# A change to a kernel

A Trainium2 kernel in raw Bass. Each change is traced through the code before it is run; then its result is given, and at the end why.

## The inputs

From the reference program:

~~~python
D_MODEL = 1024
BATCH = 1
SEQ = 256
DEPTH = 2
N_MEM = 256
HEAD_DIM = 64
MIX_WIDTH = D_MODEL
MEM_HEADS = 4
MEM_WIDTH = MEM_HEADS * HEAD_DIM
MAIN_WIDTH = MIX_WIDTH - MEM_WIDTH
SB_HEADS = MAIN_WIDTH // HEAD_DIM
CONV_WIDTH = 3
D_FF = -(-8 * D_MODEL // (3 * 256)) * 256
N_A_LAYERS = DEPTH // 2
N_B_LAYERS = DEPTH - N_A_LAYERS
BLOCK_Q = 128
EPS = 1e-6
CHUNK = 64
N_META = 16
Q_BLOCK = 128
N_MIXERS = 3
NEG_INF = -1e30
REL_BUCKETS = 32
REL_MAX_DIST = 128
REL_HEADS = 16
D_FF_2 = 2816
A_HEADS = 8
A_HD = 64
A_VD = 2 * A_HD
B_HEADS = 16
B_Q_RANK = 256
B_KV_RANK = 256
B_VD = 64
IDX_HEADS = 8
IDX_DIM = 64
TOPK_MAX = 256
C_Q_HEADS = 16
C_KV_HEADS = 2
C_GROUP = C_Q_HEADS // C_KV_HEADS
C_HD = 64
WINDOW = 128
WINDOW_CHUNKS = -(-WINDOW // CHUNK)
C_BEHIND = WINDOW_CHUNKS * CHUNK
_drawn_inputs = setup_inputs
def setup_inputs(seed=0):
    out = dict(first_inputs(seed))
    for name, value in second_inputs(seed + 1).items():
        if name != "x":
            out[name + "_2"] = value
    return out
def setup_inputs(seed=0):
    import zlib
    import numpy as np
    out = dict(_drawn_inputs(seed))
    spreads = {}
    factors = {'kv_norm': 2.742, 'mem_norm': 5.979, 'b_q_norm_2': 8.0}
    for name, (base, spread) in spreads.items():
        noise = np.random.default_rng([zlib.crc32(name.encode()), seed]).standard_normal(out[name].shape)
        drawn = base * np.exp(spread * noise) if base else spread * noise
        out[name] = __import__('jax').numpy.asarray(drawn.astype(out[name].dtype))
    for name, factor in factors.items():
        out[name] = (out[name] * factor).astype(out[name].dtype)
    return out
~~~

## The kernel

This version passes the check below. Parts that the changes do not touch are left out, as marked.

~~~python
from contextlib import ExitStack
import numpy as np
import concourse.bass as bass
from concourse import mybir
F32 = mybir.dt.float32
F32R = mybir.dt.float32r
ACT = mybir.ActivationFunctionType
ALU = mybir.AluOpType
AX = mybir.AxisListType
P = 128
D = 1024
KT = D // P
SEQ = 256
META = 16
TOK = META + SEQ
REAL = slice(META, TOK)
# ... lines 17 to 19 left out
HD = 64
# ... lines 21 to 28 left out
SLOT = 3 * KT * P
# ... lines 30 to 43 left out
G_CONV, G_LATENT, G_BQ = 104, 122, 126
# ... lines 45 to 47 left out
        self.name, self.count, self.dmas, self.size, self.first = name, count, dmas, size, None
# ... lines 49 to 73 left out
def two_blocks(nc, A, out):
    st, chunks = plan()
    ctx = ExitStack()
    def sb(name, shape, dt=F32, where=ctx):
        return where.enter_context(nc.sbuf_tensor(name, shape, dt))
    def sem(name):
        return ctx.enter_context(nc.semaphore(name))
    with ctx:
# ... lines 82 to 90 left out
        w_hi = [sb(f"w_hi{s}", [P, SLOT], F32R) for s in range(2)]
        w_lo = [sb(f"w_lo{s}", [P, SLOT], F32R) for s in range(2)]
        rstd, lnv, ssq, sq = sb("rstd", [P, TOK]), sb("lnv", [P, TOK]), sb("ssq", [P, TOK]), sb("sq", [P, 2, TOK])
        ident, ones, halves, tri = (sb(n, [P, P]) for n in ("ident", "ones", "halves", "tri"))
        eps, gains, small = sb("eps", [P, 1]), sb("gains", [P, P + KT]), sb("small", [P, 4])
# ... lines 96 to 98 left out
        with ExitStack() as one:
# ... lines 100 to 102 left out
            with ExitStack() as ph:
                act1_hi, act1_lo = sb("act1_hi", [P, FT, SEQ], F32R, ph), sb("act1_lo", [P, FT, SEQ], F32R, ph)
                gate1, up1 = sb("gate1", [P, 2, SEQ], F32, ph), sb("up1", [P, 2, SEQ], F32, ph)
            with ExitStack() as ph:
                xin, memin = sb("xin", [P, 2, D], F32, ph), sb("memin", [P, 2, D], F32, ph)
                metain = sb("metain", [META, D], F32, ph)
                vecs, vecs2 = sb("vecs", [P, P], F32, ph), sb("vecs2", [4, P], F32, ph)
            with ExitStack() as ph:
                qkv = sb("qkv", [P, 2, 3, SEQ], F32, ph)
                cu, cy = sb("cu", [P, 2, SEQ + 2], F32, ph), sb("cy", [P, 2, SEQ], F32, ph)
                vn, pm, ptm = sb("vn", [P, 2, P], F32, ph), sb("pm", [P, 4, MEM], F32, ph), sb("ptm", [P, 2, 2 * SEQ], F32, ph)
                nm1, sm1, rs1 = (sb(n, [P, 4], F32, ph) for n in ("nm1", "sm1", "rs1"))
                zm, sl = (sb(n, [P, 2, 384], F32, ph) for n in ("zm", "sl"))
                spl_hi, spl_lo = (sb(n, [P, 2, 384], F32R, ph) for n in ("spl_hi", "spl_lo"))
                tri_r, ones_r = (sb(n, [P, P], F32R, ph) for n in ("tri_r", "ones_r"))
                causal = sb("causal", [P, 384], F32, ph)
                row_sq = sb("row_sq", [P, 2, D], F32, ph)
                row_sums, row_sum = sb("row_sums", [P, 2, 2], F32, ph), sb("row_sum", [P, 2], F32, ph)
                diag = sb("diag", [P, 2, 2, P], F32, ph)
                rbT, brow = sb("rbT", [HEADS, 32], F32, ph), sb("brow", [HEADS, SPAN], F32, ph)
        bias = sb("bias", [P, HEADS, LOG])
        with ExitStack() as ph:
            act2_hi, act2_lo = sb("act2_hi", [P, FT, TOK], F32R, ph), sb("act2_lo", [P, FT, TOK], F32R, ph)
            gate2, up2 = sb("gate2", [P, 2, TOK], F32, ph), sb("up2", [P, 2, TOK], F32, ph)
        with ExitStack() as ph:
            aqkv = sb("aqkv", [P, 2, 3, TOK], F32, ph)
            asq, avn = sb("asq", [P, 2, TOK], F32, ph), sb("avn", [P, 3, P], F32, ph)
            al, apd = sb("al", [P, 2, LOG], F32, ph), sb("apd", [P, LOG], F32, ph)
            anm, asm, ars = (sb(n, [P, 3, 2], F32, ph) for n in ("anm", "asm", "ars"))
            apt, apt0 = sb("apt", [P, 384], F32, ph), sb("apt0", [P, TOK], F32, ph)
# ... lines 133 to 138 stand in the diff
            lq, rq = sb("lq", [P, 4], F32, ph), sb("rq", [P, 2, 4], F32, ph)
            bpt0 = sb("bpt0", [P, 2, SEQ], F32, ph)
            with ExitStack() as sub:
                ck, cks = (sb(n, [P, 2, TOK], F32, sub) for n in ("ck", "cks"))
                qi = sb("qi", [P, 4, SEQ], F32, sub)
# ... lines 144 to 147 left out
                ckn = sb("ckn", [P, 2, TOK], F32, sub)
# ... lines 149 to 158 left out
        bank = ctx.enter_context(nc.psum_tensor("bank", [P, 8, 512], F32))
# ... lines 160 to 172 left out
        weights_used, drained = sem("weights_used"), sem("drained")
# ... lines 174 to 186 left out
        y_full, y_hi_ready, y_ready = sem("y_full"), sem("y_hi_ready"), sem("y_ready")
# ... lines 188 to 192 left out
        s_tails, s_loga, s_probs = sem("s_tails"), sem("s_loga"), sem("s_probs")
        a_sq, a_sums, a_rms, a_qk, a_vt, a_v = (sem(n) for n in ("a_sq", "a_sums", "a_rms", "a_qk", "a_vt", "a_v"))
        a_logits, a_max, a_exp, a_pd, a_turned, a_pt = (sem(n) for n in ("a_logits", "a_max", "a_exp", "a_pd", "a_turned", "a_pt"))
        a_o, a_osq, a_osum, a_orms, a_oy = (sem(n) for n in ("a_o", "a_osq", "a_osum", "a_orms", "a_oy"))
# ... lines 197 to 202 stand in the diff
        b_sq, b_sums, b_rq, b_logits, b_max, b_exp = (sem(n) for n in ("b_sq", "b_sums", "b_rq", "b_logits", "b_max", "b_exp"))
        a_padded, b_padded = sem("a_padded"), sem("b_padded")
        b_p, b_turned, b_pt, b_o = (sem(n) for n in ("b_p", "b_turned", "b_pt", "b_o"))
        out_turned, out_a, out_v, stored = sem("out_turned"), sem("out_a"), sem("out_v"), sem("stored")
# ... lines 207 to 216 left out
        def width(c):
            return c.stop - c.start
# ... lines 219 to 222 left out
        def column(t, d):
            return t[:, d:d + 1] if isinstance(d, int) else t[:, bass.ds(d, 1)]
# ... lines 225 to 239 left out
        def stats_bank(e):
            if e == 0:
                return bank[:, 7, MEM:2 * MEM]
            return bank[:, {1: 3, 6: 6}.get(e, 7), 0:width(prep_cols[e])]
        def summed(e):
            return KT * (e - 2)
        class FeedForward:
            def __init__(self, n, cols, feeds, scale, hi, lo, gate, up, act_cols):
                self.n, self.cols, self.feeds, self.scale = n, cols, feeds, scale
                self.prep = feeds - 1
                self.hi, self.lo, self.gate, self.up, self.act_cols = hi, lo, gate, up, act_cols
# ... lines 251 to 262 left out
        INDEX_BANKS, VALUE_BANKS = (5, 6, 7, 3), (2, 4, 5, 6, 7, 2)
        out_banks = [(0, 1, 2, 3, 0, 1, 2, 3), (0, 1, 2, 4, 0, 1, 2, 4), (0, 1, 2, 6, 7, 1, 2, 6), (0, 1, 3, 4, 0, 1, 3, 4)]
        SHARED = ((3, 8), range(3, MT + 4))
        GATE, UP = slice(0, KT * P), slice(KT * P, 2 * KT * P)
# ... lines 267 to 274 stand in the diff
        def output_piece(n):
            return slice(D - LAST * P, D) if n else slice(0, D - LAST * P)
        def turned_output(n, t):
            if n:
# ... lines 279 to 286 left out
        def _(sp):
            def tiles(w, lo=0, hi=None):
                w = w if hi is None else w[:, lo:hi]
# ... lines 290 to 360 left out
            def load_bias(i):
                for col, q0, rows in ((COL_A, META, P), (COL_B, META + P, P), (COL_M, 0, META)):
                    windows = bass.AP(skewed.tensor, TOK - 1 - q0, [[HEADS * SPAN - 1, rows], [SPAN, HEADS], [1, width(col)]])
                    sp.dma_start(bias[0:rows, bass.ds(2 * i, 2), col], windows[:, bass.ds(2 * i, 2), :]).then_inc(bias_in, 16)
# ... lines 365 to 408 left out
        def _(gp):
# ... lines 410 to 468 left out
            def split_uv():
                gp.wait_ge(uv_hi_ready, 1)
                gp.tensor_tensor(uv_lo[:, :, :, :], uv[:, :, :, :], uv_hi[:, :, :, :].bitcast(F32), ALU.subtract).then_inc(uv_ready, 1)
# ... lines 472 to 484 left out
            gp.tensor_tensor(w_lo[1][:, n:2 * n], raw[1][:, n:2 * n], w_hi[1][:, n:2 * n].bitcast(F32),
                             ALU.subtract).then_inc(second_rest[1], 1)
# ... lines 487 to 496 left out
            def feed_forward(f):
                with gp.Fori(0, FT // 2) as i:
                    for s in range(2):
# ... lines 500 to 502 left out
                        gp.wait_ge(drained, f.ups.first + c + 1)
                        gp.tensor_tensor(up, gate, up, ALU.mult).then_inc(act_full, 1)
                        gp.wait_ge(act_hi_ready, f.acts + c + 1)
                        gp.tensor_tensor(tile(f.lo, c, f.act_cols), up, tile(f.hi, c, f.act_cols).bitcast(F32),
                                         ALU.subtract).then_inc(act_ready, 1)
# ... lines 508 to 559 left out
            gp.tensor_tensor(w_lo[g % 2][:, 0:n], raw[g % 2][:, 0:n], w_hi[g % 2][:, 0:n].bitcast(F32), ALU.subtract).then_inc(wo2_tile, 1)
# ... lines 561 to 568 left out
            def add_squares(c):
                gp.wait_ge(drained, st["uq"].first + c + 1)
                gp.tensor_tensor(qs[:, c % 2, 0:4:2, :], qs[:, c % 2, 0:4:2, :], qs[:, c % 2, 1:4:2, :], ALU.add).then_inc(b_sq, 1)
            gp.wait_ge(i_ckn_hi, 1)
            gp.tensor_tensor(ckn_lo[:, :, :], ckn[:, :, :], ckn_hi[:, :, :].bitcast(F32), ALU.subtract).then_inc(i_ckn_lo, 1)
            gp.wait_ge(rest_ready, st["uq"].first + 1)
            split(st["uq"].first + 1, 0, st["uq"].size).then_inc(rest_ready, 1)
            for c in range(2):
# ... lines 577 to 582 stand in the diff
                    ins = gp.tensor_tensor(bias[:, 2 * c:2 * c + 2, col], bias[:, 2 * c:2 * c + 2, col], across(score[:, col], 2), ALU.add)
                ins.then_inc(i_masked, 1)
                if c == 1:
                    split(st["uq"].first + 3, 0, st["uq"].size).then_inc(rest_ready, 1)
# ... lines 587 to 595 left out
        def _(act):
# ... lines 597 to 603 left out
            def split(stage, pair, s):
# ... lines 605 to 611 left out
                act.activation(w_hi[slot][:, 0:stage.size], raw[slot][:, 0:stage.size], ACT.Copy).then_inc(head_ready, 1)
            def split_gate_and_up(ups, pair, s, g, slot):
# ... lines 614 to 618 left out
                act.activation(w_hi[slot][:, GATE], raw[slot][:, GATE], ACT.Copy).then_inc(gate_head, 1)
                act.wait_ge(landed[slot], landed_at(ups, pair, s))
                act.wait_ge(weights_used, g - 1)
                act.activation(w_hi[slot][:, UP], raw[slot][:, UP], ACT.Copy).then_inc(head_ready, 1)
# ... lines 623 to 638 left out
            def inverse_rms(e):
                c = prep_cols[e]
                act.wait_ge(stats_done, e + 1)
                act.activation(lnv[:, c], stats_bank(e), ACT.Ln, bias=eps[:, 0:1], scale=1.0 / D).then_inc(ln_done, 1)
                act.wait_ge(ln_done, e + 1)
                act.activation(rstd_m[:, c] if e == 0 else rstd[:, c], lnv[:, c], ACT.Exp, scale=-0.5).then_inc(rstd_ready, 1)
            def y_head(n, d, c, src):
                act.activation(y_hi[:, d, c], src, ACT.Copy).then_inc(y_hi_ready, 1)
            def tile_ahead(stage):
# ... lines 648 to 650 left out
                act.activation(w_hi[g % 2][:, AHEAD], raw[g % 2][:, 0:KT * P], ACT.Copy).then_inc(tile_head, 1)
# ... lines 652 to 655 left out
            def first_tile_head(c, q, signal):
                t = slice(q * KT * P, (q + 1) * KT * P)
                act.wait_ge(first_in[c][q], 16)
                act.activation(w_hi[c][:, t], raw[c][:, t], ACT.Copy).then_inc(signal, 1)
# ... lines 660 to 688 left out
            def values_turned(n):
                act.wait_ge(v_turned, n + 1)
                act.activation(vn[:, :, :], bank[:, 6, 0:2 * P].rearrange("p (a b) -> p a b", b=P), ACT.Copy).then_inc(v_ready, 1)
            def mem_chain(u, split_next=None):
# ... lines 693 to 701 left out
                act.activation(ptm[:, :, :], bank[:, 6:8, :], ACT.Copy).then_inc(m_pt, 1)
            def split_first_tile(g):
                act.wait_ge(landed[g % 2], chunks.landed[g])
                act.wait_ge(weights_used, g - 1)
                act.activation(w_hi[g % 2][:, 0:KT * P], raw[g % 2][:, 0:KT * P], ACT.Copy).then_inc(stick_head, 1)
            def split_others(g):
                t = slice(KT * P, place(g)[0].size)
                act.activation(w_hi[g % 2][:, t], raw[g % 2][:, t], ACT.Copy).then_inc(head_ready, 1)
# ... lines 710 to 718 left out
            def pair_end(n, d):
                act.wait_ge(o_done, n + 1)
                act.activation(y_hi[:, d, REAL], bank[:, 3, 0:SEQ], ACT.Copy).then_inc(y_hi_ready, 1)
            def first_mixers(layer):
                m = st[f"mem{layer}"]
                for c in range(2 + MT):
# ... lines 725 to 739 left out
                    else:
                        act.wait_ge(y_full, c - 1)
                        act.activation(y_hi[:, c - 2, REAL], cy[:, c % 2, :], ACT.Copy).then_inc(y_hi_ready, 1)
                if not layer:
                    tile_ahead(st["wo0"])
            def diff_mixer():
                first = st["diff"].first
                def head_of_output(b):
                    act.wait_ge(a_oy, b + 1)
                    act.activation(y_hi[:, b, :], oy[:, :], ACT.Copy).then_inc(y_hi_ready, 1)
                def output_tile_head(q, signal):
# ... lines 751 to 753 left out
                    act.activation(w_hi[g % 2][:, t], raw[g % 2][:, t], ACT.Copy).then_inc(signal, 1)
                for i in range(10):
                    h, b = i - 1, i - 2
                    if 0 <= h < 8:
                        act.wait_ge(a_sums, h + 1)
                        settle(act.activation(qk_norms, qk_norms, ACT.Ln, bias=eps[:, 0:1], scale=1.0 / HD))
                        act.activation(qk_norms, qk_norms, ACT.Exp, scale=-0.5).then_inc(a_rms, 1)
# ... lines 761 to 764 left out
                    if b >= 0:
                        act.wait_ge(a_turned, b + 1)
                        act.activation(apt[:, :], bank[:, 3, 0:384], ACT.Copy)
                        act.activation(apt0[0:META, :], bank[0:META, 4, 0:TOK], ACT.Copy).then_inc(a_pt, 1)
# ... lines 769 to 774 left out
                    if 0 <= h < 8:
# ... lines 776 to 779 left out
                        act.activation(avn[:, 1:3, :], bank[:, 4, P:3 * P].rearrange("p (a b) -> p a b", b=P), ACT.Copy).then_inc(a_v, 1)
# ... lines 781 to 789 left out
                    if b >= 0:
                        act.wait_ge(a_osum, b + 1)
                        settle(act.activation(oln[:, :], bank[:, 3, 0:TOK], ACT.Ln, bias=eps[:, 0:1], scale=1.0 / P))
                        act.activation(oln[:, :], oln[:, :], ACT.Exp, scale=-0.5).then_inc(a_orms, 1)
# ... lines 794 to 798 left out
            def index():
                win, uqi = st["win"].first, st["uqi"].first
                act.wait_ge(drained, win + 1)
# ... lines 802 to 804 left out
                settle(act.activation(rcq[:, 0:SEQ], bank[:, 6, 0:SEQ], ACT.Ln, bias=eps[:, 0:1], scale=1.0 / 256))
                act.activation(rcq[:, 0:SEQ], rcq[:, 0:SEQ], ACT.Exp, scale=-0.5).then_inc(i_rcq, 1)
                act.wait_ge(i_cq, 1)
                act.activation(cq_hi[:, :, :], cq[:, :, :], ACT.Copy).then_inc(i_cq_hi, 1)
                act.wait_ge(drained, win + 2)
# ... lines 810 to 813 left out
                act.activation(rkd[:, :], bank[:, 7, 0:TOK], ACT.Ln, bias=eps[:, 0:1], scale=1.0 / HD)
                settle(act.activation(rck[:, :], bank[:, 5, 0:TOK], ACT.Ln, bias=eps[:, 0:1], scale=1.0 / 256))
                act.activation(rkd[:, :], rkd[:, :], ACT.Exp, scale=-0.5)
                act.activation(rck[:, :], rck[:, :], ACT.Exp, scale=-0.5).then_inc(i_rms, 1)
                split_ahead(uqi)
                act.wait_ge(i_ckn, 1)
                act.activation(ckn_hi[:, :, :], ckn[:, :, :], ACT.Copy).then_inc(i_ckn_hi, 1)
                for h in range(8):
                    if h == 2:
# ... lines 823 to 828 stand in the diff
                    act.activation(rel[:, h % 2, :], bank[:, INDEX_BANKS[h % 4], 0:LOGB], ACT.Relu, scale=HD ** -0.5).then_inc(i_rel, 1)
            def values(n):
                act.wait_ge(i_vb, n + 1)
                if n == 0:
                    act.wait_ge(b_padded, 1)
                k, half = width(KEY_TILES[n // 2]), n % 2
                act.activation(vb[0:k, n // 2, half * 512:(half + 1) * 512], bank[0:k, VALUE_BANKS[n], :], ACT.Copy).then_inc(i_vb_out, 1)
            def pick_mixer():
                index()
                first = st["uq"].first
                banks = bank[:, 0:2, :].rearrange("p a (b q) -> p (a b) q", q=SEQ)
                values(0)
# ... lines 841 to 847 stand in the diff
                    if i == 0:
                        for n in (1, 2):
                            values(n)
                    if i >= 4:
                        act.wait_ge(b_o, i - 3)
                        act.activation(y_hi[:, i - 4, REAL], bank[:, 2, HD:HD + SEQ], ACT.Copy).then_inc(y_hi_ready, 1)
                    if 1 <= i < 9:
                        act.wait_ge(b_sums, i)
                        settle(act.activation(lq[:, :], bank[:, 5, 384:388], ACT.Ln, bias=eps[:, 0:1], scale=1.0 / 256))
                        act.activation(rq[:, (i - 1) % 2, :], lq[:, :], ACT.Exp, scale=-0.5).then_inc(b_rq, 1)
# ... lines 858 to 862 left out
                    if 2 <= i < 10:
                        c = i - 2
                        act.wait_ge(b_max, c + 1)
                        for t, col in enumerate((COL_A, COL_B)):
                            for e in range(2):
                                p = bl[:, c % 3, e, col]
# ... lines 869 to 871 left out
                    if i >= 3:
                        act.wait_ge(b_turned, i - 2)
                        act.activation(bpt[:, :, :], bank[:, 5:7, 0:384], ACT.Copy)
                        act.activation(bpt0[0:META, :, :], bank[0:META, 7, :].rearrange("p (e q) -> p e q", e=2), ACT.Copy).then_inc(b_pt, 1)
# ... lines 876 to 879 left out
                act.activation(y_hi[:, 7, REAL], bank[:, 2, HD:HD + SEQ], ACT.Copy).then_inc(y_hi_ready, 1)
            def second_tile(stage):
                g, t = stage.first + 2, slice(KT * P, 2 * KT * P)
                act.wait_ge(weights_used, g - 1)
                act.activation(w_hi[g % 2][:, t], raw[g % 2][:, t], ACT.Copy).then_inc(head_ready, 1)
            def out_projection(n):
                stage, e, c, _ = outs[n]
                for i in range(4):
# ... lines 888 to 892 left out
                    act.wait_ge(drained, stage.first + i + 1)
# ... lines 894 to 899 left out
            def prepare_input(d, s):
# ... lines 901 to 903 left out
                act.activation(gated_sq[:, s, :], src, ACT.Square, scale=column(gains, G_FINAL + d)).then_inc(sq_ready, 1)
                act.activation(tile(xg_hi, d, REAL), src, ACT.Copy, scale=column(gains, G_REBASE + d)).then_inc(xg_hi_ready, 1)
            def input_rms():
                act.wait_ge(stats_done, 6)
                act.activation(lnv[:, REAL], stats_bank(5), ACT.Ln, bias=eps[:, 0:1], scale=1.0 / D).then_inc(ln_done, 1)
                act.wait_ge(ln_done, 6)
                act.activation(final_rstd[:, REAL], lnv[:, REAL], ACT.Exp, scale=-0.5).then_inc(rstd_ready, 1)
                act.wait_ge(input_ready, 1)
                act.activation(lnv[:, :], input_ssq, ACT.Ln, bias=eps[:, 0:1], scale=1.0 / D).then_inc(ln_done, 1)
                act.wait_ge(ln_done, 7)
                act.activation(rstd[:, :], lnv[:, :], ACT.Exp, scale=-0.5).then_inc(rstd_ready, 1)
            def feed_forward(f):
# ... lines 916 to 922 left out
                def split_halves():
# ... lines 924 to 926 left out
                    for q, signal in enumerate((half_head, head_ready)):
                        act.activation(w_hi[slot][:, q * n:(q + 1) * n], raw[slot][:, q * n:(q + 1) * n], ACT.Copy).then_inc(signal, 1)
                def up(c, s, split_next=None, split_last=None):
# ... lines 930 to 935 left out
                    act.activation(tile(f.hi, c, f.act_cols), f.up[:, s, f.act_cols], ACT.Copy).then_inc(act_hi_ready, 1)
# ... lines 937 to 946 left out
                if f.n == 4:
                    act.wait_ge(uv_in, 32)
                    act.activation(uv_hi[:, :, :, :], uv[:, :, :, :], ACT.Copy).then_inc(uv_hi_ready, 1)
# ... lines 950 to 955 left out
                def down(d, s):
                    if f.feeds < PREPS:
                        act.wait_ge(drained, downs.first + d + 1)
# ... lines 959 to 987 left out
            for n in range(2):
                act.wait_ge(out_turned, n + 1)
                act.activation(ot[:, 0, output_piece(n)], turned_output(n, 0), ACT.Copy).then_inc(out_a, 1)
        @block.vector
        def _(v):
# ... lines 993 to 997 left out
            def split(stage, pair, s):
# ... lines 999 to 1004 left out
                v.tensor_tensor(w_lo[slot][:, 0:n], raw[slot][:, 0:n], w_hi[slot][:, 0:n].bitcast(F32), ALU.subtract).then_inc(rest_ready, 1)
            def split_gate(ups, pair, s):
                slot = (ups.first + s) % 2
                v.wait_ge(gate_head, ups.acts + 2 * pair + s + 1)
                v.tensor_tensor(w_lo[slot][:, GATE], raw[slot][:, GATE], w_hi[slot][:, GATE].bitcast(F32), ALU.subtract).then_inc(gate_rest, 1)
            def split_up(ups, pair, s):
                slot = (ups.first + s) % 2
                v.wait_ge(head_ready, ups.first + 2 * pair + s + 1)
                v.tensor_tensor(w_lo[slot][:, UP], raw[slot][:, UP], w_hi[slot][:, UP].bitcast(F32), ALU.subtract).then_inc(rest_ready, 1)
# ... lines 1014 to 1024 left out
            def tile_ahead(n):
                slot = (outs[n][0].first + 2) % 2
                v.wait_ge(tile_head, (3, 4, 6, 7)[n])
                v.tensor_tensor(w_lo[slot][:, AHEAD], raw[slot][:, 0:KT * P], w_hi[slot][:, AHEAD].bitcast(F32),
                                ALU.subtract).then_inc(tile_rest, 1)
            def first_tile_of(g):
                t = slice(0, KT * P)
                v.wait_ge(head_ready, g + 1)
                v.tensor_tensor(w_lo[g % 2][:, t], raw[g % 2][:, t], w_hi[g % 2][:, t].bitcast(F32), ALU.subtract).then_inc(tile_rest, 1)
            v.wait_ge(vecs_turned, 1)
            v.tensor_copy(gains[:, 0:G_FIRST], bank[:, 7, 0:G_FIRST]).then_inc(gains_ready, 1)
            v.wait_ge(gains_ready, 1)
            first_tile = slice(0, KT * P)
            def split_first_tile(g):
                v.wait_ge(tile_head, g + 1)
                v.tensor_tensor(w_lo[g][:, first_tile], raw[g][:, first_tile], w_hi[g][:, first_tile].bitcast(F32),
                                ALU.subtract).then_inc(tile_rest, 1)
# ... lines 1042 to 1055 left out
            v.tensor_tensor(w_lo[0][:, second_tile_of], raw[0][:, second_tile_of], w_hi[0][:, second_tile_of].bitcast(F32),
                            ALU.subtract).then_inc(second_rest[0], 1)
# ... lines 1058 to 1063 left out
            v.tensor_tensor(w_lo[0][:, third_tile], raw[0][:, third_tile], w_hi[0][:, third_tile].bitcast(F32),
                            ALU.subtract).then_inc(rest_ready, 1)
# ... lines 1066 to 1088 left out
            def take(stage, u, p, to, src, factor, scale=None):
# ... lines 1090 to 1097 left out
                ins.then_inc(parts_read if p < 2 else drained, 1)
# ... lines 1099 to 1110 left out
            def stick_chain(u, take):
# ... lines 1112 to 1121 left out
                v.tensor_tensor(spl_lo[:, :, :], soft_tail, spl_hi[:, :, :].bitcast(F32), ALU.subtract).then_inc(s_soft_lo, 1)
                take(1)
                v.wait_ge(s_tails, u + 1)
                v.tensor_tensor(zm[:, :, :], zm[:, :, :], bank[:, 6:8, 0:384], ALU.subtract).then_inc(s_loga, 1)
                take(2)
            def pair_end(y_n, d):
                v.wait_ge(y_hi_ready, y_n + 1)
                v.tensor_tensor(y_lo[:, d, REAL], bank[:, 3, 0:SEQ], y_hi[:, d, REAL].bitcast(F32), ALU.subtract).then_inc(y_ready, 1)
# ... lines 1130 to 1138 left out
            def first_mixers(layer, e):
# ... lines 1140 to 1144 left out
                def take_part(u, p):
                    if u < 2:
                        factor, scale = (rstd_m[:, :], None) if p < 2 else (rstd[:, REAL], HD ** -0.5)
# ... lines 1148 to 1159 left out
                for c in range(2 + MT):
# ... lines 1161 to 1177 left out
                    else:
                        v.wait_ge(drained, m.first + c + 1)
# ... lines 1180 to 1184 left out
                        v.tensor_tensor(y_lo[:, c - 2, REAL], cy[:, c % 2, :], y_hi[:, c - 2, REAL].bitcast(F32), ALU.subtract).then_inc(y_ready, 1)
# ... lines 1186 to 1188 left out
            def diff_mixer():
# ... lines 1190 to 1199 left out
                def rest_of_output(b):
                    v.wait_ge(y_hi_ready, 2 * KT + b + 1)
                    v.tensor_tensor(y_lo[:, b, :], oy[:, :], y_hi[:, b, :].bitcast(F32), ALU.subtract).then_inc(y_ready, 1)
                for i in range(10):
# ... lines 1204 to 1212 left out
                    if 0 <= h < 8:
# ... lines 1214 to 1223 left out
                        if h == 7:
                            g, t = st["wo2"].first + 1, slice(KT * P, 2 * KT * P)
                            v.wait_ge(head_ready, g + 1)
                            v.tensor_tensor(w_lo[g % 2][:, t], raw[g % 2][:, t], w_hi[g % 2][:, t].bitcast(F32), ALU.subtract).then_inc(rest_ready, 1)
# ... lines 1228 to 1250 left out
            def index():
# ... lines 1252 to 1256 left out
                v.tensor_tensor(cq[:, :, :], bank[:, 3:5, 0:SEQ], across(rstd[:, REAL], 2), ALU.mult).then_inc(drained, 1)
# ... lines 1258 to 1264 left out
                v.tensor_tensor(cq_lo[:, :, :], cq[:, :, :], cq_hi[:, :, :].bitcast(F32), ALU.subtract).then_inc(i_cq_ready, 1)
# ... lines 1266 to 1269 left out
                v.tensor_tensor(ck[:, :, :], bank[:, 0:2, 0:TOK], across(rstd[:, :], 2), ALU.mult).then_inc(drained, 1)
                split_ahead(win + 1)
                v.wait_ge(weights_used, uqi + 1)
                v.tensor_copy(qi[:, :, :], bank[:, 3:5, :].rearrange("p a (b q) -> p (a b) q", q=SEQ)).then_inc(drained, 1)
# ... lines 1274 to 1301 left out
            def pick_mixer():
                index()
                first = st["uq"].first
                tiles = [(t, col, e) for t, col in enumerate((COL_A, COL_B)) for e in range(2)]
                def logits(c):
# ... lines 1307 to 1310 left out
                    for t, col, e in tiles:
                        ins = v.scalar_tensor_tensor(out=bl[:, c % 3, e, col], in0=bank[:, logit_bank(c) + e, col],
                                                     scalar=rq[:, c % 2, 2 * e + t:2 * e + t + 1], in1=bias[:, 2 * c + e, col], op0=ALU.mult, op1=ALU.add)
                    settle(ins)
                    for t, col in enumerate((COL_A, COL_B)):
                        ins = v.tensor_reduce(bnm[:, c % 2, t, :], bl[:, c % 3, :, col], AX.X, ALU.max, negate=True)
                    ins.then_inc(b_max, 1)
                def probs(c):
                    v.wait_ge(b_exp, c + 1)
                    settle(v.reciprocal(brs[:, c % 2, :, :], bsm[:, c % 2, :, :]))
# ... lines 1321 to 1327 stand in the diff
                        v.wait_ge(y_hi_ready, 3 * KT + i - 3)
                        v.tensor_tensor(y_lo[:, i - 4, REAL], bank[:, 2, HD:HD + SEQ], y_hi[:, i - 4, REAL].bitcast(F32),
                                        ALU.subtract).then_inc(y_ready, 1)
                    if i < 9:
# ... lines 1332 to 1340 left out
            def add_to_x(d, b, c, scale):
                return v.scalar_tensor_tensor(out=tile(x, d, c), in0=bank[:, b, 0:width(c)], scalar=scale, in1=tile(x, d, c),
                                              op0=ALU.mult, op1=ALU.add)
            def second_tile(n):
# ... lines 1345 to 1347 left out
                v.tensor_tensor(w_lo[g % 2][:, t], raw[g % 2][:, t], w_hi[g % 2][:, t].bitcast(F32), ALU.subtract).then_inc(rest_ready, 1)
            def out_projection(n):
                stage, e, c, _ = outs[n]
                for i in range(4):
                    v.wait_ge(weights_used, stage.first + i + 1)
                    add_to_x(2 * i, out_banks[n][2 * i], c, 1.0)
                    add_to_x(2 * i + 1, out_banks[n][2 * i + 1], c, 1.0).then_inc(drained, 1)
# ... lines 1355 to 1376 left out
            def feed_forward(f, before_last=None):
# ... lines 1378 to 1389 left out
                def split_halves():
                    slot, half = downs.first % 2, F // 2
                    for q, (there, count, signal) in enumerate(((half_head, f.n + 1, half_rest), (head_ready, downs.first + 1, rest_ready))):
                        t = slice(q * half, (q + 1) * half)
                        v.wait_ge(there, count)
                        v.tensor_tensor(w_lo[slot][:, t], raw[slot][:, t], w_hi[slot][:, t].bitcast(F32), ALU.subtract).then_inc(signal, 1)
                def up(c, s, first, split_next, gate_next=None):
# ... lines 1397 to 1402 left out
                    v.tensor_tensor(f.up[:, s, f.act_cols], bank[:, 2 * s + 1, 0:n], rstd[:, f.cols], ALU.mult).then_inc(drained, 1)
# ... lines 1404 to 1429 left out
                def down(d, s, next_weights=None):
                    v.wait_ge(weights_used, downs.first + d + 1)
                    add_to_x(d, 4 + s, f.cols, f.scale).then_inc(drained, 1)
# ... lines 1433 to 1465 left out
        def _(pe):
            mm = pe.matmul
            def product(to, slot, at, moving, cols, order=range(KT), before=None, start=True, stop=True):
                hi, lo = moving
# ... lines 1470 to 1477 left out
            def heads_first(to, slot, at, moving, cols, order, before, lows_ready, start=True, stop=True):
                hi, lo = moving
# ... lines 1480 to 1494 left out
            def stats(e):
# ... lines 1496 to 1498 left out
                mm(stats_bank(e), lhsT=ones[:, :], rhs=ssq[:, c], start=True, stop=True).then_inc(stats_done, 1)
            def input_stats():
                pe.wait_ge(ssq_ready, summed(7))
                pe.wait_ge(rstd_ready, 5)
                mm(stats_bank(5), lhsT=ones[:, :], rhs=ssq[:, REAL], start=True, stop=True).then_inc(stats_done, 1)
                mm(stats_bank(6)[:, 0:META], lhsT=ones[:, :], rhs=meta_ssq, start=True, stop=True)
                mm(stats_bank(6)[:, REAL], lhsT=ones[:, :], rhs=gated_ssq, start=True, stop=True).then_inc(stats_done, 1)
# ... lines 1506 to 1545 left out
            def turn_values(g, q):
                pe.wait_ge(drained, g + 1)
# ... lines 1548 to 1550 left out
            def mem_steps(u, g, q, mixer, y_n):
                def scores():
                    pe.wait_ge(drained, g + 1)
# ... lines 1554 to 1604 left out
            def mixer_part(stage, u, p, moving, cols, before=None, tiles=range(KT)):
                g, n = stage.first + u, mixer_order(stage, u)
                heads = g == 0 and p == 2 or g == 2 and p == 0
                if g == 0 and p == 0:
                    to, lows = bank[:, 0, 0:width(cols)], lambda: pe.wait_ge(tile_rest, first_tiles(stage, 0))
                    pe.wait_ge(tile_head, 1)
                    heads_first(to, 0, 0, moving, cols, range(KT // 2), before, lows, stop=False)
                    product(to, 0, 0, moving, cols, range(KT // 2, KT), before, start=False).then_inc(parts, 1)
# ... lines 1613 to 1623 left out
                if p == 2:
                    if g:
                        pe.wait_ge(drained, g)
# ... lines 1627 to 1679 left out
            def diff_steps(h):
# ... lines 1681 to 1688 left out
                def turn_values():
                    pe.wait_ge(drained, st["diff"].first + h + 1)
# ... lines 1691 to 1713 left out
                def outputs():
# ... lines 1715 to 1719 left out
                    mm(bank[:, 5, META + P:TOK], lhsT=avn[:, 2, :], rhs=apt[:, SEQ:384], start=False, stop=True).then_inc(a_o, 1)
                def out_sums():
                    pe.wait_ge(a_osq, h + 1)
                    mm(bank[:, 3, 0:TOK], lhsT=ones[:, :], rhs=osq[:, :], start=True, stop=True).then_inc(a_osum, 1)
# ... lines 1724 to 1759 left out
            def index():
                win, uqi = st["win"].first, st["uqi"].first
                pe.wait_ge(rest_ready, win + 1)
                for p in range(3):
                    if p == 1:
                        pe.wait_ge(drained, win)
# ... lines 1766 to 1793 left out
                pe.wait_ge(drained, uqi + 1)
# ... lines 1795 to 1805 left out
            def values(n):
# ... lines 1807 to 1814 left out
                for i, (r, c, u) in enumerate([(r, c, u) for r in range(2) for c, u in ((ckn_hi, uv_hi), (ckn_lo, uv_hi), (ckn_hi, uv_lo))]):
                    ins = mm(bank[0:width(keys), VALUE_BANKS[n], :], lhsT=c[:, r, keys], rhs=u[:, r, h, :].rearrange("p h n -> p (h n)"),
                             start=i == 0, stop=i == 5)
                ins.then_inc(i_vb, 1)
            def latent_product(g, b, tiles=range(4)):
                for t in tiles:
                    to = bank[:, b + t // 2, (t % 2) * SEQ:(t % 2 + 1) * SEQ]
                    for k in range(2):
                        w = slice(k * 512 + t * P, k * 512 + (t + 1) * P)
                        mm(to, lhsT=w_hi[g % 2][:, w], rhs=cq_hi[:, k, :], start=k == 0, stop=False)
                        mm(to, lhsT=w_hi[g % 2][:, w], rhs=cq_lo[:, k, :], start=False, stop=False)
                        ins = mm(to, lhsT=w_lo[g % 2][:, w], rhs=cq_hi[:, k, :], start=False, stop=k == 1)
                return ins
            def pick_queries(c):
                g = st["uq"].first + c
                pe.wait_ge(rest_ready, g + 1)
                if c:
# ... lines 1832 to 1837 stand in the diff
                    if c < 2:
                        pe.wait_ge(i_rel, 8)
                        pe.wait_ge(i_kk, 1)
                        pe.wait_ge(i_vb_out, 2 * c + 3)
# ... lines 1842 to 1852 stand in the diff
                                    if c:
                                        pe.wait_ge(b_rq, c)
                                    pe.wait_ge(b_sq, c + 1)
                                    n = 2 * t + r
                                    sums = mm(bank[:, 5, 384 + n:385 + n], lhsT=qs[:, c % 2, n // 2 * 2, n % 2 * P:(n % 2 + 1) * P], rhs=ones[:, 0:1],
# ... lines 1858 to 1873 left out
                def outputs():
# ... lines 1875 to 1877 left out
                    for k, (cols, p) in enumerate(probs):
                        for e in range(2):
                            v = slice((2 * c + e) * HD, (2 * c + e + 1) * HD)
                            ins = mm(bank[half(e), 2, cols], lhsT=vb[:, k, v], rhs=p[:, e, :], start=k == 0, stop=k == 2)
                    ins.then_inc(b_o, 1)
                return logits, turn_probs, outputs
            def pick_mixer():
                index()
                steps = [pick_steps(c) for c in range(8)]
                LOGITS, TURN, OUTPUTS = range(3)
                for n in range(2, 6):
                    values(n)
                for i in range(1, 11):
# ... lines 1891 to 1896 stand in the diff
                        early(3, 0, range(4, 5))
                    else:
                        early(3, 1, range(4, 5))
                        early(3, 2, range(5))
# ... lines 1901 to 1914 left out
            def out_piece(n, i, q, order, before=None, **flags):
                stage, _, cols, _ = outs[n]
                at = AHEAD.start if (i, q) == (2, 0) else q * KT * P
                return product(bank[:, out_banks[n][2 * i + q], 0:width(cols)], (stage.first + i) % 2, at, (y_hi, y_lo), cols,
# ... lines 1919 to 1921 left out
            def early(n, p, places=range(EARLY)):
# ... lines 1923 to 1931 left out
                else:
                    pe.wait_ge(drained, outs[n][0].first)
# ... lines 1934 to 1938 left out
            def out_projection(n, *done):
                stage, _, _, order = outs[n]
                for i in range(4):
                    g = stage.first + i
                    for q in range(2):
                        if q == 1 or i != 2 or len(done) < 5:
                            pe.wait_ge(drained, max(g - 1, stage.first))
# ... lines 1946 to 1961 left out
            def feed_forward(f, before_last=None):
                ups, downs, n = f.ups, f.downs, width(f.cols)
                late = f.prep not in (6, 9)
                def up(c, s, before=None, between=None):
# ... lines 1966 to 1974 left out
                    pe.wait_ge(drained, ups.first + c - 1)
# ... lines 1976 to 2009 left out
                def down(d, s, before):
                    pe.wait_ge(drained, downs.first + d - 1)
                    product(bank[:, 4 + s, 0:n], (downs.first + s) % 2, 0, (f.hi, f.lo), f.act_cols, range(FT), before).then_inc(weights_used, 1)
# ... lines 2013 to 2020 left out
                pe.wait_ge(drained, downs.first)
# ... lines 2022 to 2046 left out
            def output(n):
                for i, d in enumerate(range(KT - LAST, KT) if n else range(KT - LAST)):
                    pe.wait_ge(drained, ffns[5].downs.first + d + 1)
# ... lines 2050 to 2067 left out
~~~

## The check

Each version is built for the chip and then run in the instruction-level simulator with its race detector on. The run must end, and the outputs must be finite and agree with the reference within bounds. A version can fail by a data race, a semaphore race, a deadlock, NaN or inf, wrong values, a read of memory that it has not written, or a refusal by the build. The simulator fills memory that was never written with NaN and refuses most reads of bytes that still belong to an earlier tile. The race detector takes semaphore waits and drains, with what follows from them, as order. Queue order serves between TensorE's matmuls and transposes, except in the row-tile case below; on another engine it does not order a compute instruction's write after an earlier compute instruction's read, whatever the distance. It also counts as data races, when nothing orders them, two engines on one PSUM bank and 32-partition quadrant, reads included; two matmuls from different row tiles of one tiling mode into one bank and quadrant; and two Pool instructions in which different Q7 cores both read or both write the same 16 partitions, the cores being counted from each operand's start partition. A wait on an engine's compute instruction covers its earlier compute instructions. Most reads of SBUF or PSUM bytes last written under another tensor's name are refused, padding included.

## Change 1, to the kernel above

~~~diff
--- before.py
+++ after.py
@@ -133,6 +133,7 @@
             osq, oln, oy = (sb(n, [P, TOK], F32, ph) for n in ("osq", "oln", "oy"))
         with ExitStack() as ph:
             kk = sb("kk", [P, 2, TOK], F32, ph)
+            kk_hi, kk_lo = sb("kk_hi", [P, 2, TOK], F32R, ph), sb("kk_lo", [P, 2, TOK], F32R, ph)
             cq_hi, cq_lo = sb("cq_hi", [P, 2, SEQ], F32R, ph), sb("cq_lo", [P, 2, SEQ], F32R, ph)
             kid, wi, top = sb("kid", [P, TOK], F32, ph), sb("wi", [P, 2, 8], F32, ph), sb("top", [P, 2, 8], F32, ph)
             rel, score, vb = sb("rel", [P, 2, LOGB], F32, ph), sb("score", [P, LOGB], F32, ph), sb("vb", [P, 3, D], F32, ph)
@@ -197,6 +198,7 @@
         i_cqs, i_cq_sum, i_rcq, i_cq, i_cq_hi, i_cq_ready = (sem(n) for n in ("i_cqs", "i_cq_sum", "i_rcq", "i_cq", "i_cq_hi", "i_cq_ready"))
         i_sq, i_sums, i_rms, i_ckn = (sem(n) for n in ("i_sq", "i_sums", "i_rms", "i_ckn"))
         i_ckn_hi, i_ckn_lo = sem("i_ckn_hi"), sem("i_ckn_lo")
+        i_kk_hi, i_kk_lo, b_q_lo = sem("i_kk_hi"), sem("i_kk_lo"), sem("b_q_lo")
         uv_hi_ready, uv_ready = sem("uv_hi_ready"), sem("uv_ready")
         i_kid, i_kk, i_wt, i_w, i_dot, i_rel, i_score = (sem(n) for n in ("i_kid", "i_kk", "i_wt", "i_w", "i_dot", "i_rel", "i_score"))
         i_vb, i_vb_out, i_mask, i_masked = sem("i_vb"), sem("i_vb_out"), sem("i_mask"), sem("i_masked")
@@ -267,8 +269,11 @@
         FEEDS = (0, 1, 3, 5)
         AHEAD = slice(2 * KT * P, 3 * KT * P)
         EARLY = 6
+        SPLIT_FROM = 2
         def queries(c):
             return raw[c % 2][:, 2 * KT * P:].rearrange("p (r q) -> p r q", q=SEQ)
+        def late_queries(c):
+            return [w[c % 2][:, 2 * KT * P:2 * KT * P + 4 * P].rearrange("p (r q) -> p r q", q=P) for w in (w_hi, w_lo)]
         def logit_bank(c):
             return 6 if c == 1 else 3
         LAST = 2
@@ -577,6 +582,8 @@
                 add_squares(c)
                 if c == 0:
                     split(st["uq"].first + 2, 0, st["uq"].size).then_inc(rest_ready, 1)
+            gp.wait_ge(i_kk_hi, 1)
+            gp.tensor_tensor(kk_lo[:, :, :], kk[:, :, :], kk_hi[:, :, :].bitcast(F32), ALU.subtract).then_inc(i_kk_lo, 1)
             gp.wait_ge(i_mask, 1)
             for c in range(1, 8):
                 for col in (COL_A, COL_B):
@@ -823,6 +830,9 @@
                         for r in range(2):
                             ins = act.activation(kk[:, r, :], ckn[:, r, :], ACT.Copy, scale=column(gains, G_BQ + r))
                         ins.then_inc(i_kk, 1)
+                        for r in range(2):
+                            ins = act.activation(kk_hi[:, r, :], ckn[:, r, :], ACT.Copy, scale=column(gains, G_BQ + r))
+                        ins.then_inc(i_kk_hi, 1)
                     act.wait_ge(i_dot, h + 1)
                     if h >= 2:
                         act.wait_ge(i_score, 2 * h - 2)
@@ -841,7 +851,11 @@
                 for i in range(11):
                     if i < 8:
                         act.wait_ge(weights_used, first + i + 1)
-                        act.activation(queries(i), banks, ACT.Copy)
+                        if i < SPLIT_FROM:
+                            act.activation(queries(i), banks, ACT.Copy)
+                        else:
+                            act.activation(queries(i)[:, :, 0:P], banks[:, :, 0:P], ACT.Copy)
+                            act.activation(late_queries(i)[0], banks[:, :, P:SEQ], ACT.Copy)
                         if i >= 2:
                             act.wait_ge(b_sums, i - 1)
                         act.activation(qs[:, i % 2, :, :], banks, ACT.Square).then_inc(drained, 1)
@@ -1321,7 +1335,14 @@
                     for t, col, e in tiles:
                         ins = v.tensor_scalar(bl[:, c % 3, e, col], bl[:, c % 3, e, col], brs[:, c % 2, t, e:e + 1], None, ALU.mult)
                     ins.then_inc(b_p, 1)
+                banks = bank[:, 0:2, :].rearrange("p a (b q) -> p (a b) q", q=SEQ)
+                def low_queries(c):
+                    hi, lo = late_queries(c)
+                    v.wait_ge(drained, first + c + 1)
+                    v.tensor_tensor(lo, banks[:, :, P:SEQ], hi.bitcast(F32), ALU.subtract).then_inc(b_q_lo, 1)
                 for i in range(1, 12):
+                    if SPLIT_FROM <= i < 8:
+                        low_queries(i)
                     if i == 11:
                         tile_ahead(3)
                     if i >= 4:
@@ -1832,6 +1853,8 @@
                     pe.wait_ge(drained, g)
                 else:
                     pe.wait_ge(drained, st["win"].first + 2)
+                if c > SPLIT_FROM:
+                    pe.wait_ge(b_q_lo, c - SPLIT_FROM)
                 latent_product(g, 0).then_inc(weights_used, 1)
             def pick_steps(c):
                 def logits():
@@ -1842,11 +1865,21 @@
                     else:
                         pe.wait_ge(b_max, c if c > 2 else 1)
                     pe.wait_ge(drained, st["uq"].first + c + 1)
+                    if c >= SPLIT_FROM:
+                        pe.wait_ge(i_kk_lo, 1)
+                        pe.wait_ge(b_q_lo, c - SPLIT_FROM + 1)
                     for e in range(2):
                         for t, col in enumerate((COL_A, COL_B)):
                             for r in range(2):
-                                ins = mm(bank[:, logit_bank(c) + e, col], lhsT=queries(c)[:, 2 * e + r, t * P:(t + 1) * P],
-                                         rhs=kk[:, r, 0:width(col)], start=r == 0, stop=r == 1)
+                                to = bank[:, logit_bank(c) + e, col]
+                                if t and c >= SPLIT_FROM:
+                                    hi, lo = (q[:, 2 * e + r, :] for q in late_queries(c))
+                                    mm(to, lhsT=hi, rhs=kk_hi[:, r, :], start=r == 0, stop=False)
+                                    mm(to, lhsT=hi, rhs=kk_lo[:, r, :], start=False, stop=False)
+                                    ins = mm(to, lhsT=lo, rhs=kk_hi[:, r, :], start=False, stop=r == 1)
+                                else:
+                                    ins = mm(to, lhsT=queries(c)[:, 2 * e + r, t * P:(t + 1) * P], rhs=kk[:, r, 0:width(col)],
+                                             start=r == 0, stop=r == 1)
                                 if e == 0:
                                     if c >= 3:
                                         pe.wait_ge(b_pt, c - 2)
@@ -1891,6 +1924,7 @@
                     if i < 8:
                         pick_queries(i)
                     elif i == 8:
+                        pe.wait_ge(b_q_lo, 8 - SPLIT_FROM)
                         early(3, 0, range(4))
                     elif i == 9:
                         early(3, 1, range(4))
~~~

### Trace

1. The hunks, in order.
 - Buffers: `kk_hi`, `kk_lo`, each [P, 2, 272] F32R. Semaphores: `i_kk_hi`, `i_kk_lo`, `b_q_lo`.
 - `SPLIT_FROM = 2`. `late_queries(c)` views columns 2048..2559 of `w_hi[c % 2]` and `w_lo[c % 2]` as [P, 4, 128].
 - Pool: `kk_lo = kk - kk_hi`, before the mask loop.
 - ACT: `kk_hi` from `ckn` at h == 2. For i >= 2 the second query half goes to `late_queries(i)[0]`.
 - Vector: `low_queries(i)` for i = 2..7 reads banks 0 and 1 and writes `w_lo`.
 - PE: a `b_q_lo` wait in `pick_queries`. In `logits`, two waits and three F32R products per r for t == 1. A wait before `early(3, 0, range(4))`.

2. Space. The two tiles add 2 * 2 * 272 * 4 = 4352 bytes per partition in the pick phase. That total cannot be formed, since its other allocations are left out. The competing phase with `act2_hi/lo` takes 47872 bytes plus 4352 for its gate tiles, so the pick phase need not be the deepest. No refusal is shown.

3. Shapes and legality. `late_queries` has 512 columns, r = 4 and q = 128, equal to `banks[:, :, P:SEQ]`. `kk_hi[:, r, :]` is 272 wide, while the old operand was `0:width(col)`. COL_B starts at query META + P = 144 and its last query is 271, so its keys span 272; `LOGB` itself is left out. Vector takes one PSUM input and one SBUF input, within the limit in the Trainium skill's PSUM page of one PSUM tensor input per instruction. Pool touches only SBUF. Both operands of each new matmul are F32R and written by engine instructions with F32R outputs.

4. Who writes `kk_hi` and `kk_lo`? ACT issues the two `kk` writes, then the two `kk_hi` writes, then increments `i_kk_hi`. Pool waits for 1, which covers the earlier `kk` writes too. PE waits `i_kk_lo` >= 1 at c >= 2, which gives it both halves through Pool. `kk_hi` and `kk_lo` are written in full (both r, 272 columns).

5. Does the later read of `ckn` outlive it? `ckn` lies in `sub`, whose bytes are reused. The new reads precede head 2's `i_rel` increment, number 3. PE waits `i_rel` 8 before the first logits, so Vector's logit work is ordered. ACT's own later writes need a wait, since ACT queue order does not order a write after a read. At h = 7 ACT waits `i_score` >= 12. Score work on head 3 or later must follow its `rel`, so it follows `i_rel` 3, though the lines that increment `i_score` are left out. The read is therefore covered before `qs` is written.

6. ACT, trips. At i = 0 and 1 the old copy runs. At i = 2 ACT waits `weights_used` first+3, writes raw[0] columns for queries 0..127, `w_hi[0]` 2048..2559, then the squares with `drained`, count first+3. That count covers all three. At i = 7 slot 1 and count first+8 follow the same form.

7. WAR on the slots, c = 4 over c = 2. Readers of `w_hi[0]` are PE logits(2) and Vector `low_queries(2)`. ACT waits for `pick_queries(4)`, issued on PE in loop trip 4, while logits(2) belongs to trip 3. That queue's MATMULs complete in order, as the Trainium skill's TensorE page states, so logits(2) is done. `pick_queries(4)` also waited `b_q_lo` >= 2, that is, low_queries 2 and 3. Vector's write of `w_lo[0]` waits `drained` first+5, behind the same PE point. For c = 2 the earlier users of these columns (down weights, the `win` stage) are older PE work, also behind `weights_used` first+3.

8. Can the uq weights hit columns 2048 and up? `latent_product` reads w = k*512 + t*128, ending at 1024. Output tiles take 0..2047. Only `AHEAD` = 2048..3071 overlaps. Vector's `tile_ahead(3)` comes at i == 11, after Vector consumed logits(7) at i = 8, hence after PE read `w_lo`. The ACT call site for wo3 is left out. If it follows the exp of c = 7, `b_max` >= 8 orders it behind logits(7) and `low_queries(7)`; after the `b_sums` wait at i = 8, logits(6) is also done. A call before i = 8 would collide, but no printed line shows one. This remains the only open spot.

9. PSUM banks 0 and 1. `low_queries(c)` waits `drained` first+c+1, set by ACT's last read, so ACT and Vector do not overlap. PE rewrites the banks in `pick_queries(c+1)`, which waits `b_q_lo` >= c-1: for c = 2, 1; for c = 6, 5. After c = 7, `early(3, 0, ...)` uses bank 0 behind `b_q_lo` >= 6, and low_queries 2..7 make exactly 6. ACT's next read follows that PE write. Logits use 3, 4, 6 and 7, sums 5, outputs 2.

10. Deadlock. At i = 2 Vector waits for ACT i = 2, which needs `pick_queries(2)` (no `b_q_lo` wait) and `b_sums` 1 from logits(0). Both precede anything Vector does after the wait. PE trip 3 needs `b_q_lo` 1: given. Vector i = 4 waits ACT i = 4, which needs `pick_queries(4)`, behind PE trip 3: logits(2), turn(0). Turn(0) needs `b_p` 1, produced by Vector in trip 2 if the order logits(i-1), probs(i-2) holds, as the bound `i < 9` suggests. ACT at i = 4 reaches `drained` before `y_hi`, so Vector's y wait follows harmlessly. Trip 7 repeats this with `pick_queries(7)` after turn(5), `b_p` 6 from Vector i = 6. No cycle.
 Pool: `i_kk_hi` comes at ACT h == 2, before the `drained` counts Pool has already waited for; it cannot stall the masks or `add_squares(2)`.

11. Values. hi*hi + hi*lo + lo*hi omits only lo*lo. Start is at the first product with r == 0, stop at the last with r == 1. The interleaved sums go to bank 5, so the COL_B group is not cleared. COL_A's group is closed before COL_B starts. `lhsT` index 2*e + r matches the old one, and t == 1 holds queries 128..255 in both.

12. Semaphores. Each new one has one incrementing engine and rising waits, so no ambiguous count arises.

13. Weighing: no certain fault was found. The riskiest new access is PE overwriting banks 0 and 1 under Vector's new read, closed by `pe.wait_ge(b_q_lo, c - SPLIT_FROM)` and the wait before `early`. The remaining doubts are ACT's unseen `AHEAD` write (a data race if early) and space. The forecast is a pass.

Verdict before the run: it passes the check (chance of passing: 80 in 100).

### Result

The version passed the check.

## Why change 1 passed

A near version failed with a data race:

~~~text
PsumBankConflict: PSUM bank conflict (core 0): PE WRITE(bank) and the earlier DVE READ(bank) both use PSUM bank 0, partitions 0-31, and nothing orders them: the earlier instruction is DVE instruction #1166 and engine PE is only synchronized with DVE instructions through #1165.
Prior Instruction I-5641 : DVE TensorTensor wait:S[drained]>=197 out=[dt.float32r@w_lo1_set+2048:[[3072, 128], [1, 512]]] in=[dt.float32@bank_set+128:[[4096, 128], [256, 4], [1, 128]], dt.float32@w_hi1_set+2048:[[3072, 128], [1, 512]]] op=AluOpType.subtract  update:S[b_q_lo]++1
[cut]
~~~

From that version to this one:

~~~diff
--- before.py
+++ after.py
@@ -1925,4 +1925,5 @@
                         pick_queries(i)
                     elif i == 8:
+                        pe.wait_ge(b_q_lo, 8 - SPLIT_FROM)
                         early(3, 0, range(4))
                     elif i == 9:
~~~

The riskiest place is the end of the loop. The change makes Vector a second reader of the query banks: `low_queries(c)` runs `v.tensor_tensor(lo, banks[:, :, P:SEQ], hi.bitcast(F32), ALU.subtract)` after ACT has raised `drained`. A PE wait for ACT alone therefore no longer frees banks 0 and 1.

For c = 2 to 6 the next PE overwrite is `pick_queries(c + 1)`, held by `pe.wait_ge(b_q_lo, c - SPLIT_FROM)`. After c = 7 no `pick_queries` follows. The next writer is `early(3, 0, range(4))`, which writes bank 0, since `out_banks[3]` begins with 0. The line `pe.wait_ge(b_q_lo, 8 - SPLIT_FROM)` asks for 6, the number of increments from c = 2 to 7.

The near version lacks only that line. Its message names a PE write and DVE instruction #1166, I-5641, the `low_queries` subtract: it reads `bank_set`, writes `w_lo1_set+2048` and increments `b_q_lo`. PE is ordered only through #1165. Slot 1 and the protected earlier trips make c = 7 likely, and `early` the likely PE writer.

The deciding rule comes from the check and the message: two engines on one PSUM bank and quadrant need an order. The Trainium skill's PSUM page says unordered accesses of this kind raise a hardware error when they coincide. The near version on a chip: not run.

The trace in hindsight. The forecast was right. Step 9 decided it: it named the three guards on banks 0 and 1 and counted six increments, and step 13 ranked that access first.

Step 10 has a false count. It says of trip 7 "after turn(5), `b_p` 6 from Vector i = 6". By its own order, `pick_queries(7)` follows PE trip 6, which holds turn(3), needing `b_p` 4; Vector i = 5 gives that with probs(3). The absence of a cycle stands.

The orders in steps 7, 8 and 10 (logits, turns, probs per trip), the `i_score` claim in step 5 and the ACT call for wo3 in step 8 rested on left-out lines. The pass settles the space doubt, the operand widths and, for the simulator, the `AHEAD` write.

To carry over. When a change adds a second engine as reader of a PSUM bank, check every later overwrite of that bank for a wait on the new reader, including the different code that takes the bank over after the loop's last trip.
